# A change to a kernel

A Trainium2 kernel in raw Bass. Each change is traced through the code before it is run; then its result is given, and at the end why.

## The inputs

From the reference program:

~~~python
D_MODEL = 1024
BATCH = 1
SEQ = 256
DEPTH = 2
N_MIXERS = 2
EPS = 1e-6
LRU_WIDTH = 1280
LRU_BLOCKS = 10
LRU_BLOCK_W = LRU_WIDTH // LRU_BLOCKS
LRU_CONV = 4
LRU_C = 8.0
N_HEADS = 16
HEAD_DIM = 64
N_KV = 4
GROUP = N_HEADS // N_KV
N_BRANCH = 3
CMP_BLOCK = 32
CMP_STRIDE = 16
CMP_HIDDEN = 256
SEL_BLOCK = 64
N_SELECT = 8
WINDOW = 512
Q_BLOCK = 64
FORCED_BONUS = 1e4
NEG = -1e30
Q_COLS = N_HEADS * HEAD_DIM
KV_COLS = 2 * N_KV * HEAD_DIM
NSA_IN = Q_COLS + N_BRANCH * KV_COLS + N_BRANCH * N_HEADS
D_FF = 3072
FFN_CONV = 3
GRID_W = 64
CTX_LEN = 256
CONV_W = 512
CONV_K = 31
NA_HEADS = 8
NA_W = NA_HEADS * HEAD_DIM
NA_KH_MAX = 8
NA_KW = 16
NA_QCW = 16
NA_KCW = 32
NA_NCB = GRID_W // NA_QCW
GQA_Q_HEADS = 8
GQA_KV_HEADS = 2
GQA_Q_W = GQA_Q_HEADS * HEAD_DIM
GQA_KV_W = GQA_KV_HEADS * HEAD_DIM
Q_BLOCK_2 = 128
FFN_HIDDEN = ((8 * D_MODEL + 767) // 768) * 256
ROPE_THETA = 10000.0
NEG_2 = -1e30
IN_WIDTH = sum(IN_SPLITS)
_drawn_inputs = setup_inputs
def setup_inputs(seed=0):
    out = dict(first_inputs(seed))
    for name, value in second_inputs(seed + 1).items():
        if name != "x":
            out[name + "_2"] = value
    return out
def setup_inputs(seed=0):
    import zlib
    import numpy as np
    out = dict(_drawn_inputs(seed))
    spreads = {}
    factors = {'lru_gate_b': 3.116,
     'nsa_cmp_b1': 8.0,
     'ffn_conv_b': 3.666,
     'b_mod_2': 4.288,
     'norm1_g_2': 6.2,
     'norm2_g_2': 2.696,
     'conv_b_2': 8.0,
     'conv_ln_g_2': 6.082,
     'conv_ln_b_2': 8.0,
     'na_rpb_2': 8.0,
     'q_norm_g_2': 8.0,
     'k_norm_g_2': 8.0}
    for name, (base, spread) in spreads.items():
        noise = np.random.default_rng([zlib.crc32(name.encode()), seed]).standard_normal(out[name].shape)
        drawn = base * np.exp(spread * noise) if base else spread * noise
        out[name] = __import__('jax').numpy.asarray(drawn.astype(out[name].dtype))
    for name, factor in factors.items():
        out[name] = (out[name] * factor).astype(out[name].dtype)
    return out
~~~

## The kernel

This version passes the check below. Parts that the changes do not touch are left out, as marked.

~~~python
import itertools
import numpy as np
import concourse.bass as bass
from concourse import mybir
from contextlib import ExitStack
F32 = mybir.dt.float32
F32R = mybir.dt.float32r
ALU = mybir.AluOpType
ACT = mybir.ActivationFunctionType
AX = mybir.AxisListType.X
P = 128
D = 1024
KD = D // P
S = 256
S2 = 2 * S
# ... lines 16 to 21 left out
KF1 = FF1 // P
# ... lines 23 to 32 left out
KC = CW // P
# ... lines 34 to 38 left out
NEG = -1e30
TILES = 32
HALF = TILES // 2
SLOTS = 4
JOB = 8
SPLITS = 4
AHEAD = SPLITS - 1
# ... lines 46 to 51 stand in the diff
        where[name] = at
        at += n
    where["end"] = at
    return where
PARAM = columns([
    ("lru_g", KD), ("nsa_g", KD), ("ffn_g", 2 * KD), ("final_g", KD), ("norm1", 2 * KD), ("norm2", 2 * KD),
    ("final2", KD), ("lru_cw", KL * CONV_L), ("lru_cb", KL), ("gate_b", 2 * KL), ("a_param", KL),
    ("ffn_cw", 2 * KF1 * CONV_F), ("ffn_cb", 2 * KF1), ("cmp_b1", 4), ("cmp_pos", 2 * HALF),
# ... lines 60 to 67 left out
DOTS_AT = {"ffn_out0": (0, 2, 4), "cmp": (0, 1), "nsa_out": (0, 3), "ffn_out1": (0,), "gates00": (1, 2, 3, 6), "gates01": (1, 2, 3, 6), "gates02": (1, 2, 3, 6),
           "mlp_in0a": (4, 5, 8, 9, 12, 13, 16, 17), "mlp_out0a": (0, 1, 2, 3, 4),
# ... lines 70 to 135 left out
USED, _c = {}, [0] * 8
for _name, _uses in BANKS:
    USED[_name] = list(_c)
    _c = [a + b for a, b in itertools.zip_longest(_c, _uses, fillvalue=0)]
def out_bank(stage, m):
    if stage == "out1":
        return (m + 4) % 8, 0
    return ((m + 6) % 8, 0) if stage == "lru_out" else (m % 4, m // 4)
HIDDEN, _c = {}, 0
for _name, _chunks in ([("ffn0", KF1), ("ffn1", KF1)] + [(f"mlp{_l}{_p}", _n) for _l in range(DEPTH) for _p, _n in (("a", 2 * HALF_A), ("b", 2 * HALF_B))]):
    HIDDEN[_name] = _c
    _c += _chunks
class Count:
    def __init__(self, base=0):
        self.base, self.k, self.per, self.n = base, 0, 0, None
    def next(self, k=1):
        if self.n is None:
            self.base += k
            return self.base
        self.k += k
        return self.n * self.per + (self.base + self.k)
    def enter(self, per):
        self.per = per
    def at(self, n):
        self.n, self.k = n, 0
    def leave(self, steps):
        assert self.k == self.per, (self.k, self.per)
        self.base += self.per * steps
        self.n = None
def steps(eng, count, *counts, peel=0):
    for c, per in counts:
        c.enter(per)
    turns = count // BODIES
    def body(n):
        for c, _ in counts:
            c.at(n)
    for n in range(peel * BODIES):
        body(n)
        yield n, n % BODIES, n // BODIES
    if turns > peel:
        with eng.Fori(peel, turns) as i:
            for j in range(BODIES):
                n = i * BODIES + j
                body(n)
                yield n, j, i
    for j in range(count - turns * BODIES):
        n = turns * BODIES + j
        body(n)
        yield n, j, turns
    for c, _ in counts:
        c.leave(count)
# ... lines 187 to 210 left out
def program(nc, wstream, params_in, consts_in, rpb_in, c_in, x_in, out):
    ctx = ExitStack()
    with ctx:
        def sb(name, shape, kind=F32):
            return ctx.enter_context(nc.sbuf_tensor(name, shape, kind))
        def sem(name):
            return ctx.enter_context(nc.semaphore(name))
# ... lines 218 to 225 left out
        ones = sb("ones", [P, P])
        eps = sb("eps", [P, 1])
        rs = sb("rs", [P, S2])
        small = sb("small", [P, 320])
        mods = sb("mods", [P, 2, 48, 2])
        mod_parts = sb("mod_parts", [P, 48, 2, 2])
        gn = sb("gn", [P, 2, 2, KD])
# ... lines 233 to 245 left out
        hid_hi = sb("hid_hi", [P, KF1 * S + 128], F32R)
        hid_lo = sb("hid_lo", [P, KF1 * S + 128], F32R)
        def part(at, *shape):
            n = int(np.prod(shape))
            assert at + n <= ARENA, at + n
            a = arena[:, at:at + n]
            if len(shape) == 2:
                a = a.rearrange("p (a b) -> p a b", b=shape[1])
            if len(shape) == 3:
                a = a.rearrange("p (a b c) -> p a b c", b=shape[1], c=shape[2])
            return a
        def par(name, i=0, n=1):
            return prm[:, PARAM[name] + i:PARAM[name] + i + n]
        def con(name, i, n):
            return cst[:, CONST[name] + i:CONST[name] + i + n]
        ident, rope = (con(n, 0, P) for n in ("ident", "rope"))
        l_y, l_x, l_r, l_i, l_b, l_t = (part(i * KL * S, KL, S) for i in range(6))
        hidden_end = 2 * (KF1 * S + 128)
        f_conv, f_gelu, f_prod = (part(hidden_end + i * 2 * S, 2, S) for i in range(3))
# ... lines 265 to 271 stand in the diff
        n_v = part(6144, 2, 512)
        n_gate = part(7168, 2, 48)
        n_gate_rows = part(5120, S)
        n_blk = part(7264, 32, KV * NCMP)
        n_hid = part(9184, 4, KV * CMPW)
        n_ck = part(9696, KV * NCMP)
        n_cs = part(16672, 2, HEADS * NCMP)
        n_vz = part(10016, HEADS, DH)
        n_pc = part(11040, 2, HEADS * CMPW)
        n_pcT = part(12064, 2, KV, P)
        n_c = (part(14112, D), part(15136, D))
        n_c2 = (part(2048, D), part(2048 + D, D))
# ... lines 284 to 306 left out
        ctx_sum, ctx_one = part(16160, S), part(16160 + S, S)
        ctx_t = part(16160, 2, S)
        s_cm = small[:, 0:16]
        s_cs = small[:, 16:32]
        s_cr = small[:, 32:48]
        s_max = small[:, 48:56]
        s_sum = small[:, 56:64]
# ... lines 314 to 319 stand in the diff
        ps = [banks[:, i, :] for i in range(8)]
        acc, psS, psT, psO = ps, ps[4:6], ps[6], ps[7]
        head_turns, head_sums, key_factor = (ps[4], ps[5]), ps[6], ps[3]
        score_pairs, turn_pair, out_banks = (banks[:, 4:6, :], banks[:, 2:4, :]), banks[:, 6:8, :], (ps[0], ps[1])
        cmp_scores = [ps[q][:, 0:HEADS * NCMP] for q in range(2)]
        nav_banks = (0, 1, 6, 7)
        landed = [sem(f"landed{s}") for s in range(SLOTS)]
        raw_used = sem("raw_used")
        weights_rounded, weights_ready, weights_used = (sem(n) for n in ("weights_rounded", "weights_ready", "weights_used"))
        pool_written = sem("pool_written")
        params_landed, x_landed, rpb_landed, ctx_landed = sem("params_landed"), sem("x_landed"), sem("rpb_landed"), sem("ctx_landed")
        acc_full = [sem(f"acc_full{b}") for b in range(8)]
        acc_free = [sem(f"acc_free{b}") for b in range(8)]
        squares_ready, sums_ready, root_ready = (sem(n) for n in ("squares_ready", "sums_ready", "root_ready"))
        h_rounded = sem("h_rounded")
        token_summed, second_mean, token_inverted, root_spread = (sem(n) for n in ("token_summed", "second_mean", "token_inverted", "root_spread"))
        squares_gained, gained_summed = sem("squares_gained"), sem("gained_summed")
        ctx_squared, ctx_mean, ctx_root, ctx_root_ready = (sem(n) for n in ("ctx_squared", "ctx_mean", "ctx_root", "ctx_root_ready"))
        ctx_gain_ready, ctx_scaled, ctx_full, ctx_h_ready = (sem(n) for n in ("ctx_gain_ready", "ctx_scaled", "ctx_full", "ctx_h_ready"))
        squares_summed, mean_ready = sem("squares_summed"), sem("mean_ready")
        x_summed, x_mean, first_tap = sem("x_summed"), sem("x_mean"), sem("first_tap")
        gate_scaled, token_roots, root_inverted = sem("gate_scaled"), sem("token_roots"), sem("root_inverted")
        scaled_ready, h_ready = sem("scaled_ready"), sem("h_ready")
        act_tile_ready = sem("act_tile_ready")
        dve_tile_ready = sem("dve_tile_ready")
        pe_aux_full, pe_aux_free = sem("pe_aux_full"), sem("pe_aux_free")
        operand_ready = sem("operand_ready")
        act_operand_ready = sem("act_operand_ready")
        score_full, score_max, prob_exp, prob_ready = (sem(n) for n in ("score_full", "score_max", "prob_exp", "prob_ready"))
        turned_full, turned_ready, o_full, o_free = (sem(n) for n in ("turned_full", "turned_ready", "o_full", "o_free"))
        dve_step, act_step, pool_step = sem("dve_step"), sem("act_step"), sem("pool_step")
        c_landed, c_ready, mod_summed, c_copied = sem("c_landed"), sem("c_ready"), sem("mod_summed"), sem("c_copied")
        rpb_ready = sem("rpb_ready")
        head_summed, head_rooted, head_spread, head_turned = (sem(n) for n in ("head_summed", "head_rooted", "head_spread", "head_turned"))
        rope_step = sem("rope_step")
        ones_ready, consts_landed = sem("ones_ready"), sem("consts_landed")
        conv_done, ln_summed = sem("conv_done"), sem("ln_summed")
# ... lines 357 to 362 stand in the diff
        block = ctx.enter_context(nc.Block())
        def split_jobs(one):
            def ahead(stage, g, turn=0):
                job = FIRST_JOB[stage] + g
                per = BODIES * TILES // JOB
                if isinstance(turn, int):
                    job, turn = job + per * turn, 0
                    if job + AHEAD > RUN_LAST[job]:
                        return
                one(job + AHEAD, turn)
# ... lines 373 to 380 left out
        def _(sp):
# ... lines 382 to 385 left out
            def free(v, turn):
                o = v - SLOTS
                if HALF_KIND[o] == SPLIT:
                    sp.wait_ge(weights_ready, turn * (SLOTS * HALF // JOB) + (LAST_JOB[o] + 1))
                elif HALF_KIND[o] == DIRECT:
                    sp.wait_ge(raw_used, turn * SLOTS + (PLACE[o] + 1))
# ... lines 392 to 423 left out
        def _(pool):
            for e in range(2):
                nc.gpsimd.memset(mod_parts[:, :, e, :], 0.0).then_inc(pool_written, 1)
            pstep = Count()
            def split_hidden(stage, units, products, hidden, N):
                for n, j, i in steps(pool, units, (pstep, 2)):
                    for e in range(2):
                        hi, lo = (v[:, bass.ds(n * 2 + e, 1), :].rearrange("p a b -> p (a b)")[:, 0:N] for v in hidden)
                        pool.wait_ge(acc_free[2 + e], n + (USED[stage][2 + e] + 1))
                        nc.gpsimd.tensor_copy(hi, products[:, e, 0:N]).then_inc(pool_step, 1)
                        pool.wait_ge(pool_step, pstep.next())
                        nc.gpsimd.tensor_tensor(lo, products[:, e, 0:N], hi.bitcast(F32), ALU.subtract).then_inc(pool_written, 1)
# ... lines 436 to 451 left out
            def both_sums():
                for m in range(KD):
                    if m < KD - 1:
# ... lines 455 to 458 left out
                        if m == 0:
                            add = nc.gpsimd.tensor_copy(gained_sum, gained[:, 0, :])
                        else:
                            pool.wait_ge(gained_summed, m)
                            add = nc.gpsimd.tensor_tensor(gained_sum, gained_sum, gained[:, m % 2, :], ALU.add)
# ... lines 464 to 493 left out
            for l in range(DEPTH):
# ... lines 495 to 503 left out
                def add_chunks(total, tiles):
                    for c in range(1, KC):
                        add = nc.gpsimd.tensor_tensor(total, tiles[:, 0, 0:N] if c == 1 else total, tiles[:, c, 0:N], ALU.add)
# ... lines 507 to 521 left out
        def _(pe):
            state = {"release": None, "closing": None, "h": h_at[S]}
            squares, hr, taken = Count(), Count(), Count()
            summed, inverted = Count(2), Count()
            oper, aoper = Count(), Count()
            jobs_done = Count()
            def mm(*a, **k):
                ins = nc.tensor.matmul(*a, **k)
                if state["release"]:
                    ins.then_inc(state["release"], 1)
                state["release"], state["closing"] = state["closing"], None
                return ins
# ... lines 534 to 578 left out
            def plain_root(N):
                token_root(N, [(part(17152, N), part(17152 + 2 * N, N))], [2 * q for q in range(N // P)])
# ... lines 581 to 592 left out
            def dual_unit(banks, stage, N, per, ctx_done=None):
                width = 3
                M = S if ctx_done else N
                ws = ctx_done or [job(stage, m) for m in range(width)]
                if not ctx_done:
                    for m in range(width):
                        free(banks, m, 0)
                for k in range(KD):
                    pe.wait_ge(h_ready, hr.next(per))
                    for m in range(width):
                        ins = product(acc[m][:, 0:M], ws[m](k), h_(k, 0, M), k == 0, k == KD - 1)
                        if k == KD - 1:
                            ins.then_inc(acc_full[m], 1)
                            job_done()
                w = job(stage, width)
                free(banks, width, 0)
                for k in range(KD):
                    ins = product(acc[width][:, 0:N], w(k), h_(k, 0, N), k == 0, k == KD - 1)
                ins.then_inc(acc_full[width], 1)
                job_done()
            def gemm_group(banks, stage, u, n, N=S, first=0, between=None, first_job=None):
                for m in range(4):
                    w = job(stage, m, u) if first_job is None else job(stage, first_job + m)
                    free(banks, m, n)
                    for k in range(KD):
                        if first and m == 0:
                            pe.wait_ge(h_ready, hr.next(first))
                        ins = product(acc[m][:, 0:N], w(k), h_(k, 0, N), k == 0, k == KD - 1)
                    ins.then_inc(acc_full[m], 1)
                    job_done()
                    if between:
                        between(m)
# ... lines 625 to 724 left out
            def softmax(layer=None, begun=0, after={}):
                jobs = attention_jobs(layer)
                pairs = len(jobs) // 2
                base = jobs_done.base
                for v in range(pairs + 3):
                    if begun <= v < pairs:
                        score_pair(layer, v)
                    if v >= 4 and v % 2 == 0:
# ... lines 733 to 760 left out
                        for n in range(last + 1):
                            for p in range(2):
                                val, pr, first = terms[p][n]
# ... lines 764 to 888 left out
            def dual(l):
# ... lines 890 to 926 left out
                def turn(c):
                    src = a_gq[:, c, :] if c < 4 else a_gk
                    bank = c if c < 4 else 0
                    pe.wait_ge(acc_free[bank], USED[f"gq{l}" if c < 4 else f"gkv{l}"][bank] + 1)
# ... lines 931 to 933 left out
                def head_squares():
                    for b in range(4):
                        tok = slice(b * P, (b + 1) * P)
# ... lines 937 to 940 left out
                def spread_key():
                    pe.wait_ge(operand_ready, oper.next())
                    pe.wait_ge(acc_free[3], USED[f"nav{l}"][3])
# ... lines 944 to 956 left out
                def in_nav(j):
                    if j == 2:
                        spread_key()
                    if j == 3:
                        pe.wait_ge(rotated, 6 * (l + 1))
                        pe.wait_ge(acc_free[2], USED[f"nav{l}"][2])
# ... lines 963 to 966 left out
                pe.wait_ge(o_free, jobs_done.base // 4)
                def conv_sums(n):
                    def between(m):
# ... lines 970 to 977 left out
                    return between
                for br in range(3):
                    for n in range(2):
                        gemm_group(f"gates{l}{br}", f"gates{l}{br}", n, n, N=N, between=conv_sums(n) if br == 0 else None)
# ... lines 982 to 987 left out
                                pe.wait_ge(branch_split, (3 * l + br) * KC + k + 1)
                            ins = product(acc[m % 4][:, 0:N], w(m % 2 * KC + k), [branch_hi[N][:, k, 0:N], branch_lo[br][:, k, 0:N]],
                                          k == 0, k == KC - 1)
                        ins.then_inc(acc_full[m % 4], 1)
                        if m % 2:
                            job_done()
                if l:
# ... lines 995 to 1007 stand in the diff
            plain_root(S)
        @block.scalar
        def _(act):
            tiles, scaled_c, jobs_done, sums, tokens = (Count() for _ in range(5))
            cen = Count()
            def full(stage, b, n):
                act.wait_ge(acc_full[b], n + (USED[stage][b] + 1))
            def freed(stage, b, n):
                act.wait_ge(acc_free[b], n + (USED[stage][b] + 1))
            def go(o, i, f, **k):
                return nc.scalar.activation(o, i, f, **k)
            def root_of(N, bank, width, summed, rows=P):
                act.wait_ge(*summed)
                go(rs[0:rows, 0:N], bank[0:rows, 0:N], ACT.Sqrt, scale=1.0 / width, bias=eps[0:rows, :]).then_inc(root_ready, 1)
            def token_squares(N, ready):
                go(tok[:, 8:9], eps[:], ACT.Sqrt)
                ready(KD - 1)
                go(part(17152 + 2 * N, N), x[:, KD - 1, 0:N], ACT.Square).then_inc(squares_ready, 1)
                act.wait_ge(token_summed, tokens.next())
                go(tok[:, 0:2 * (N // P)], psT[:, 0:2 * (N // P)], ACT.Sqrt, scale=1.0 / D, bias=eps[:]).then_inc(root_ready, 1)
            def shifted(tiles, l, shift, slot=0, mid=None):
                for n, (k, s) in enumerate(tiles):
                    act.wait_ge(scaled_ready, scaled_c.next())
                    go(h_at[S if l else S2][0][:, k, s * S:(s + 1) * S], scaled[:, slot + n % (8 - slot), :], ACT.Identity,
                       bias=mods[:, l, shift + k, s:s + 1]).then_inc(h_rounded, 1)
                    if n == 5 and mid:
                        mid()
            def round_job(job, turn):
                half = JOBS[job][0]
                act.wait_ge(landed[half % SLOTS], turn * 16 + 16 * (half // SLOTS + 1))
                if job >= SPLITS:
                    act.wait_ge(weights_used, turn * (SLOTS * HALF // JOB) + (job - SPLITS + 1))
                go(w_hi[:, job % SPLITS, :], raw_job(job), ACT.Copy).then_inc(weights_rounded, 1)
            ahead, start_run = split_jobs(round_job)
            def after(stage):
                return lambda k: freed(stage, *out_bank(stage, k))
            def copy(stage, b, n, o, i, func=ACT.Copy, **k):
                full(stage, b, n)
                go(o, i, func, **k).then_inc(acc_free[b], 1)
# ... lines 1047 to 1049 left out
            for k in range(KD):
                go(scaled[:, k, :], x[:, k, 0:S], ACT.Square).then_inc(squares_ready, 1)
            round_job(0, 0)
            root_of(S, psO, D, (x_mean, 1))
            for k in range(KD):
                act.wait_ge(scaled_ready, scaled_c.next())
                go(h_at[S][0][:, k, 0:S], scaled[:, k, :], ACT.Copy).then_inc(h_rounded, 1)
# ... lines 1057 to 1061 left out
            def lru_sigmoid(n):
# ... lines 1063 to 1065 left out
                go(l_i[:, n, :], acc[b][:, S:S2], ACT.Sigmoid, bias=par("gate_b", KL + n)).then_inc(acc_free[b], 1)
            for j in range(16):
# ... lines 1068 to 1071 left out
                if j < KL:
                    full("lru_in", j % 4, j // 4)
                    go(l_x[:, j, :], acc[j % 4][:, 0:S], ACT.Identity, scale=par("lru_cw", j * CONV_L + CONV_L - 1),
                       bias=par("lru_cb", j)).then_inc(first_tap, 1)
# ... lines 1076 to 1101 left out
            def ffn(l):
                st = f"ffn_in{l}"
# ... lines 1104 to 1146 left out
            def softmax(layer, after):
                jobs = attention_jobs(layer)
                pairs = len(jobs) // 2
                base = jobs_done.base
                for v in range(pairs + 4):
                    if 2 <= v < pairs + 2:
                        u = v - 2
                        kind, t, _, q = jobs[2 * u]
                        act.wait_ge(turned_full, base // 2 + u + 1)
                        if u >= 2:
                            act.wait_ge(o_full, base // 4 + (u - 2) // 2 + 1)
# ... lines 1158 to 1160 left out
                        go(used_pair(pT[:, (2 * u) % 4:(2 * u) % 4 + 2, :], kind, q), used_pair(turn_pair, kind, q), ACT.Copy).then_inc(turned_ready, 1)
                    if v < pairs:
                        kind, t, _, q = jobs[2 * v]
                        act.wait_ge(score_max, base // 2 + v + 1)
# ... lines 1165 to 1172 left out
                    if v >= 5 and v % 2 == 1:
# ... lines 1174 to 1178 left out
                        go(o[:, t, q * P:(q + 2) * P], out_banks[out_ % 2][:, 0:S], ACT.Copy).then_inc(o_free, 1)
# ... lines 1180 to 1211 left out
            for i in range(4):
                copy("cmp", i % 2, i // 2, n_hid[:, i, :].rearrange("p (g c) -> p g c", c=CMPW)[:, :, 0:NCMP],
                     acc[i % 2][:, 0:KV * NCMP].rearrange("p (g c) -> p g c", c=NCMP), func=ACT.Gelu_apprx_tanh, bias=par("cmp_b1", i))
# ... lines 1215 to 1219 left out
            def both_squares():
                go(tok[:, 12:13], eps[:], ACT.Sqrt)
                after("ffn_out1")(KD - 1)
                go(part(17152 + 2 * S, S), x[:, KD - 1, 0:S], ACT.Square)
                go(last_gained, x[:, KD - 1, 0:S], ACT.Square, scale=par("final_g", KD - 1)).then_inc(squares_ready, 1)
                tokens.next()
                act.wait_ge(second_mean, 1)
                go(tok[:, 0:4], tok[:, 0:4], ACT.Sqrt)
# ... lines 1228 to 1233 stand in the diff
                    token_squares(S2, after("mlp_out0b"))
                shifted([(k, 0) for k in range(KD)], l, 0, mid=lambda: ahead(f"in{l}", 0))
                go(tok[:, 15:16], eps[:], ACT.Sigmoid)
                for n in range(2):
                    for m in range(4):
                        if n + m:
                            ahead(f"in{l}", 4 * n + m)
                        if m >= 2:
                            e = m - 2
                            act.wait_ge(acc_free[e], USED[f"conv_in{l}"][e] + n)
                            copy(f"conv_in{l}", m, n, s_p[:, e, 0:N], acc[m][:, 0:N], func=ACT.Sigmoid)
                    if l:
                        shifted([(k, 1) for k in range(4 * n, 4 * n + 4)], l, 0, slot=4)
                for m in range(4):
                    ahead(f"in{l}", 8 + m)
                    if m < 2:
                        act.wait_ge(acc_free[m], USED[f"conv_in{l}"][m] + 2)
# ... lines 1251 to 1264 left out
                for m in range(4):
                    ahead(f"in{l}", 18 + m)
                    copy(f"nak{l}", m, 0, a_nak[:, m, :], acc[m][:])
                    if m == 2:
                        act.wait_ge(head_summed, l + 1)
                        go(head_root[:, 0:8 * (N // P)], head_sums[:, 0:8 * (N // P)], ACT.Sqrt, scale=1.0 / DH, bias=eps[:])
                        go(head_root[:, 32:40], head_sums[:, 32:40], ACT.Sqrt, scale=1.0 / DH, bias=eps[:]).then_inc(head_rooted, 1)
# ... lines 1272 to 1279 left out
                def branch_round(br):
                    if br == 0:
                        act.wait_ge(o_free, jobs_done.base // 4)
# ... lines 1283 to 1286 left out
                    for c in range(KC):
                        go(branch_hi[N][:, c, 0:N], (a_naq, a_gq, a_cy)[br][:, c, 0:N], ACT.Copy).then_inc(branch_rounded, 1)
                for br in range(3):
                    for n in range(2):
                        for m in range(4):
                            ahead(f"gates{l}{br}", 4 * n + m)
                            copy(f"gates{l}{br}", m, n, a_sig[:, 4 * n + m, 0:N], acc[m][:, 0:N], func=ACT.Sigmoid)
                            if (l, br, n, m) == (0, 0, 0, 0):
                                act.wait_ge(c_landed, 96)
                                for s in range(2):
                                    go(a_c[s], a_c[s], ACT.Silu).then_inc(c_ready, 1)
                            if (n, m) == (0, 1 + (br > 0)):
                                branch_round(br)
                            if (br, n, m) == (0, 1, 0):
                                for c in range(KC):
                                    act.wait_ge(centred, cen.next())
                                    go(ln_sq[:, c, 0:N], a_cy[:, c, 0:N], ACT.Square).then_inc(act_operand_ready, 1)
                            if (br, n, m) == (1, 0, 0):
                                root_of(N, psO, CW, (ln_summed, l + 1))
                    if br == 1:
                        for c in range(KC):
                            act.wait_ge(centred, cen.next())
                            go(a_cy[:, c, 0:N], a_cy[:, c, 0:N], ACT.Silu, scale=par("ln_g", l * KC + c),
                               bias=par("ln_b", l * KC + c)).then_inc(act_operand_ready, 1)
                    if br < 2:
                        for g in range(4):
                            ahead(f"branch{l}{br}", g)
                for m in range(KD):
                    freed(f"branch{l}2", m % 4, m // 4)
# ... lines 1316 to 1336 stand in the diff
                        ahead(f"mlp_out{l}{p}", g)
            for l in range(DEPTH):
                dual(l)
            token_squares(S, after("mlp_out1b"))
        @block.vector
        def _(dve):
            V = nc.vector
            step, roots, at, sums, aux, turn_c, jobs_done, rounded, hn, spreads = (Count() for _ in range(10))
            def link(ins):
                ins.then_inc(dve_step, 1)
                dve.wait_ge(dve_step, step.next())
            def full(stage, b, n):
                dve.wait_ge(acc_full[b], n + (USED[stage][b] + 1))
            def inverse(N):
                dve.wait_ge(root_ready, roots.next())
                link(V.reciprocal(rs[:, 0:N], rs[:, 0:N]))
            def spread_root():
                dve.wait_ge(root_ready, roots.next())
                V.reciprocal(tok[:, 0:8], tok[:, 0:8]).then_inc(token_inverted, 1)
                dve.wait_ge(root_spread, spreads.next())
            def h_tiles(tiles, gain, root, to, bias=None, slot=0, mid=None):
                h_hi, h_lo = to
                slots = 8 - slot
                for n in range(len(tiles) + 2):
                    if n < len(tiles):
                        k, s = tiles[n]
                        c = slice(s * S, (s + 1) * S)
                        if n >= slots:
                            dve.wait_ge(h_ready, hn.base + n - slots + 1)
                        V.scalar_tensor_tensor(out=scaled[:, slot + n % slots, :], in0=x[:, k, c], scalar=gain(k, s), in1=root[:, c],
                                               op0=ALU.mult, op1=ALU.mult).then_inc(scaled_ready, 1)
                    if n >= 2:
                        k, s = tiles[n - 2]
                        c = slice(s * S, (s + 1) * S)
                        dve.wait_ge(h_rounded, rounded.next())
                        t, hi = scaled[:, slot + (n - 2) % slots, :], h_hi[:, k, c].bitcast(F32)
# ... lines 1373 to 1376 left out
                        ins.then_inc(h_ready, 1)
# ... lines 1378 to 1380 left out
            def rest_job(job, turn):
                dve.wait_ge(weights_rounded, turn * (SLOTS * HALF // JOB) + (job + 1))
                V.tensor_tensor(w_lo[:, job % SPLITS, :], raw_job(job), w_hi[:, job % SPLITS, :].bitcast(F32),
                                ALU.subtract).then_inc(weights_ready, 1)
# ... lines 1385 to 1409 left out
            def scaled_lo(k, gain):
                dve.wait_ge(h_rounded, rounded.next())
# ... lines 1412 to 1521 left out
            def ffn(l):
                st = f"ffn_in{l}"
# ... lines 1524 to 1556 left out
            def score_top(layer, v):
                jobs, base = attention_jobs(layer), jobs_done.base
# ... lines 1559 to 1570 left out
                if kind == "na" and q < 2:
                    for p in range(2):
                        head = 2 * t + p
                        bias = a_rpb[:, head * 6 + 2 - 2 * q:head * 6 + 6 - 2 * q, :].rearrange("p a b -> p (a b)")
# ... lines 1575 to 1632 left out
            for kv in range(2):
                for g in range(2):
                    ahead("nsa_kv", 4 + 2 * kv + g)
                for m in range(2 * kv, 2 * kv + 2):
                    full("nsa_kv", m, 1)
                    V.tensor_tensor(n_k[:, m // 2, m % 2, :], acc[m][:, 0:S], rs[:, 0:S], ALU.mult).then_inc(acc_free[m], 1)
                if kv == 1:
                    ahead("nsa_gate", 0)
                    full("nsa_gate", 2, 0)
                    V.tensor_tensor(acc[2][0:48, 0:S], acc[2][0:48, 0:S], rs[0:48, 0:S], ALU.mult).then_inc(gate_scaled, 1)
# ... lines 1643 to 1654 left out
            for m in range(2):
                dve.wait_ge(acc_free[m], USED["cmp"][m] + 2)
# ... lines 1657 to 1661 left out
            def cmp_top(q):
# ... lines 1663 to 1671 left out
                V.tensor_tensor(sc3, sc3, s_cm.unsqueeze(2).broadcast_to([P, HEADS, NCMP]), ALU.subtract).then_inc(dve_tile_ready, 1)
            def cmp_scale(q):
                sc3 = n_cs[:, q, :].rearrange("p (h c) -> p h c", c=NCMP)
                dve.wait_ge(act_tile_ready, at.next())
# ... lines 1676 to 1679 left out
                V.tensor_tensor(n_pc[:, q, :].rearrange("p (h c) -> p h c", c=CMPW)[:, :, 0:NCMP], sc3,
                                con("cmp_mask", q * NCMP, NCMP).unsqueeze(1).broadcast_to([P, HEADS, NCMP]), ALU.mult).then_inc(operand_ready, 1)
                dve.wait_ge(operand_ready, KL + 1 + q + 1)
            def cmp_values():
                full("cmp2", 7, 0)
# ... lines 1685 to 1693 left out
                    V.tensor_copy(n_pcT[:, q, :, :].rearrange("p g k -> p (g k)"), ps[q][:]).then_inc(pe_aux_free, 1)
            cmp_top(0)
            score_scale(None, 0)
            cmp_scale(0)
            cmp_top(1)
            cmp_values()
            cmp_scale(1)
# ... lines 1701 to 1709 stand in the diff
                        gains(0, 1)
                    b, n = out_bank(stage, m)
                    full(stage, b, n)
                    for s in range(N // S):
                        o = x[:, m, s * S:(s + 1) * S]
                        ins = V.scalar_tensor_tensor(out=o, in0=acc[b][:, s * S:(s + 1) * S], scalar=mods[:, l, gate + m, s:s + 1], in1=o,
                                                     op0=ALU.mult, op1=ALU.add)
                    ins.then_inc(acc_free[b], 1)
            def dual_tiles(tiles, which, l, slot=0, mid=None):
                h_tiles(tiles, lambda k, s: gn[:, which, s, k:k + 1], psO, h_at[S if l else S2], lambda k, s: mods[:, l, 24 * which + k, s:s + 1], slot, mid)
            def both_roots():
                dve.wait_ge(token_summed, 1)
                link(V.tensor_scalar(tok[:, 0:4], psT[:, 0:4], 1.0 / D, EPS, ALU.mult, ALU.add))
                link(V.reciprocal(tok[:, 8:12], tok[:, 0:4]))
                V.tensor_tensor(tok[:, 4:8], tok[:, 8:12], psT[:, 4:8], ALU.mult).then_inc(second_mean, 1)
                dve.wait_ge(root_ready, roots.next())
                link(V.reciprocal(tok[:, 0:8], tok[:, 0:8]))
                V.tensor_tensor(tok[:, 4:8], tok[:, 4:8], tok[:, 0:4], ALU.mult).then_inc(token_inverted, 1)
                dve.wait_ge(root_spread, spreads.next())
            def dual(l):
# ... lines 1730 to 1744 left out
                V.tensor_tensor(a_rpb, a_rpb, con("na_mask", 0, GRID).unsqueeze(1).broadcast_to([P, 48, GRID]), ALU.add).then_inc(rpb_ready, 1)
# ... lines 1746 to 1751 left out
                def first_taps(half):
                    for c in (2 * half, 2 * half + 1):
                        V.tensor_scalar(cy[:, c, 0:ns, :], a_u3[:, c, 0:ns, 0:S], par("conv_w", (l * KC + c) * CONV_K), par("conv_b", l * KC + c),
                                        ALU.mult, ALU.add).then_inc(dve_step, 1)
# ... lines 1756 to 1761 left out
                for n in range(2):
                    if n:
                        ahead(f"in{l}", 4 * n)
                        if l == 0:
                            for e in range(2):
                                dve.wait_ge(acc_free[e], USED[f"conv_in{l}"][e] + 1)
# ... lines 1768 to 1774 left out
                    for e in range(2):
# ... lines 1776 to 1780 left out
                        dve.wait_ge(acc_free[2 + e], USED[f"conv_in{l}"][2 + e] + n + 1)
# ... lines 1782 to 1793 left out
                def rotate(c):
# ... lines 1795 to 1799 left out
                    V.tensor_tensor(src, src, rs[:, 0:S], ALU.add).then_inc(rotated, 1)
                    dve.wait_ge(rotated, 6 * l + c + 1)
                at_tap = 0
                for g in range(16):
# ... lines 1804 to 1806 left out
                    if g == 14:
                        dve.wait_ge(head_rooted, l + 1)
                        V.reciprocal(head_root[:, 0:8 * (N // P)], head_root[:, 0:8 * (N // P)])
                        V.reciprocal(head_root[:, 32:40], head_root[:, 32:40]).then_inc(operand_ready, 1)
# ... lines 1811 to 1824 left out
                for br in range(3):
                    st = f"branch{l}{br}"
                    for g in range(8):
                        ahead(f"gates{l}{br}", g)
                        if (br, g) == (0, 4):
                            dve.wait_ge(pe_aux_full, aux.next())
                            link(V.tensor_scalar(rs[:, 0:N], psT[:, 0:N], 1.0 / CW, None, ALU.mult))
                            for c in range(KC):
                                V.tensor_tensor(a_cy[:, c, 0:N], a_cy[:, c, 0:N], rs[:, 0:N], ALU.subtract).then_inc(centred, 1)
                        if (br, g) == (1, 2):
                            inverse(N)
                            for c in range(KC):
                                V.tensor_tensor(a_cy[:, c, 0:N], a_cy[:, c, 0:N], rs[:, 0:N], ALU.mult).then_inc(centred, 1)
# ... lines 1838 to 1840 left out
                        if g == 3 + (br > 0):
                            for c in range(KC):
                                dve.wait_ge(branch_rounded, (3 * l + br) * KC + c + 1)
                                o = (a_naq, a_gq, a_cy)[br][:, c, 0:N]
                                V.tensor_tensor(branch_lo[br][:, c, 0:N], o, branch_hi[N][:, c, 0:N].bitcast(F32), ALU.subtract).then_inc(branch_split, 1)
                    for m in range(KD + 2 * (br == 2)):
                        if br == 2 and m >= 2:
                            dve.wait_ge(h_rounded, rounded.next())
                            V.tensor_tensor(h_at[N][1][:, m - 2, 0:N], a_y[:, m - 2, 0:N], h_at[N][0][:, m - 2, 0:N].bitcast(F32), ALU.subtract).then_inc(h_ready, 1)
                        if m >= KD:
                            continue
                        full(st, m % 4, m // 4)
                        if m < 4:
                            dve.wait_ge(acc_free[m], USED[f"gates{l}{br}"][m] + 2)
# ... lines 1855 to 1857 left out
                        else:
                            link(V.tensor_tensor(g, a, g, ALU.mult))
                            V.tensor_tensor(o, o, g, ALU.add).then_inc(acc_free[m % 4], 1)
                        if m % 2:
                            ahead(st, m // 2)
                if l == 0:
                    mod_finish(MOD_FIRST["gates00"], MOD_FIRST["mlp_in0a"])
# ... lines 1865 to 1875 stand in the diff
                            ahead(st, 4 * j, i)
                        if l == 0:
                            dots(st, 4 * n, m_c)
                        ahead(st, 4 * j + 1, i)
                        if l == 0:
                            dots(st, 4 * n + 1, m_c)
                        for e in range(2):
                            ahead(st, 4 * j + 2 + e, i)
                            full(st, 2 + e, n)
                            dve.wait_ge(acc_free[e], n + (USED[st][e] + 1))
                            product(f"mlp{l}{p}", n, e, m_prod[:, e, 0:N], m_silu[:, e, 0:N], acc[2 + e][:, 0:N])
                    if (l, p) == (0, "a"):
                        mod_finish(MOD_FIRST["mlp_in0a"], 24)
                    dual_residual(f"mlp_out{l}{p}", l, 40, N, 2 * units)
            for l in range(DEPTH):
                dual(l)
            spread_root()
# ... lines 1893 to 1946 left out
        for part in parts:
# ... lines 1948 to 1975 left out
        for b, (name, at) in enumerate((("w_na_out_2", 1), ("w_gqa_out_2", 2), ("w_conv_out_2", 0))):
# ... lines 1977 to 2036 left out
~~~

## The check

Each version is built for the chip and then run in the instruction-level simulator with its race detector on. The run must end, and the outputs must be finite and agree with the reference within bounds. A version can fail by a data race, a semaphore race, a deadlock, NaN or inf, wrong values, a read of memory that it has not written, or a refusal by the build. The simulator fills memory that was never written with NaN and refuses most reads of bytes that still belong to an earlier tile.

## Change 1, to the kernel above

~~~diff
--- before.py
+++ after.py
@@ -46,6 +46,7 @@
 BODIES = 2
 HALF_A, HALF_B = 6, 5
 DEPTH = 2
+SHIFTED = S + 2
 def columns(parts):
     at, where = 0, {}
     for name, n in parts:
@@ -265,7 +266,8 @@
         m_silu, m_prod = (part(hidden_end + i * 2 * S2, 2, S2) for i in range(2))
         f_out = part(0, KD, S)
         f_hidden = [v[:, 0:KF1 * S].rearrange("p (c t) -> p c t", t=S) for v in (hid_hi, hid_lo)]
-        m_hidden = {n: [v[:, at:at + KF1 * S].rearrange("p (c t) -> p c t", t=S2) for v in (hid_hi, hid_lo)] for n, at in ((S, 0), (S2, 16))}
+        m_hidden = {S: f_hidden, S2: [v[:, 16:16 + KF1 * S].rearrange("p (c t) -> p c t", t=S2) for v in (hid_hi, hid_lo)]}
+        gained_h = [v[:, KF1 * S // 2:KF1 * S].rearrange("p (k t) -> p k t", k=KD) for v in (hid_hi, hid_lo)]
         n_q = part(0, KD, S)
         n_kc = part(2048, 2, KV, S)
         n_k = part(4096, 2, KV // 2, S)
@@ -314,6 +316,7 @@
         s_rec = small[:, 64:72]
         sca = small[:, 92:132]
         rs_token = small[:, 200:204]
+        shift_out = small[:, 224:228]
         tok = small[:, 208:224]
         head_root = small[:, 148:188]
         banks = ctx.enter_context(nc.psum_tensor("ps", [P, 8, 512], F32))
@@ -357,6 +360,7 @@
         decay_ready, pads_ready, first_done = sem("decay_ready"), sem("pads_ready"), sem("first_done")
         rotated, centred = sem("rotated"), sem("centred")
         ln_added = sem("ln_added")
+        mlp_mean, gate_rooted = sem("mlp_mean"), sem("gate_rooted")
         blocks_ready = sem("blocks_ready")
         branch_rounded, branch_split = sem("branch_rounded"), sem("branch_split")
         out_ready, out_stored = sem("out_ready"), sem("out_stored")
@@ -995,13 +999,23 @@
                     latents_out("out1")
                 else:
                     hidden_out("out0", KD, h_at[N], N, lambda k: pe.wait_ge(h_ready, hr.next()))
-                plain_root(N)
+                    plain_root(N)
+                def mean_between(m):
+                    if m == 0:
+                        pe.wait_ge(squares_summed, summed.next())
+                        mm(psO[:, 0:S], ones[:], part(17152, S), start=True, stop=False)
+                        pe.wait_ge(squares_ready, squares.next())
+                        mm(psO[:, 0:S], ones[:], part(17152 + 2 * S, S), start=False, stop=True).then_inc(mlp_mean, 1)
+                if l:
+                    state["h"] = gained_h
                 for p, units in (("a", HALF_A), ("b", HALF_B)):
                     for n, j, i in steps(pe, units, peel=int(p == "a")):
-                        if p == "a" and isinstance(n, int) and n == 0:
-                            dual_unit(f"mlp_in{l}a", f"mlp_in{l}a", N, N // S)
+                        opening = p == "a" and isinstance(n, int) and n == 0
+                        if opening and not l:
+                            dual_unit("mlp_in0a", "mlp_in0a", N, N // S)
                         else:
-                            gemm_group(f"mlp_in{l}{p}", f"mlp_in{l}{p}", n, n, N=N)
+                            gemm_group(f"mlp_in{l}{p}", f"mlp_in{l}{p}", n, n, N=SHIFTED if l else N,
+                                       first=int(opening), between=mean_between if opening else None)
                     hidden_out(f"mlp_out{l}{p}", 2 * units, m_hidden[N], N, lambda k: hidden_there(f"mlp{l}{p}", k))
             for l in range(DEPTH):
                 dual(l)
@@ -1228,6 +1242,7 @@
                 go(tok[:, 4:8], tok[:, 4:8], ACT.Sqrt, scale=1.0 / D, bias=eps[:]).then_inc(root_ready, 1)
             def dual(l):
                 N = S2 if l == 0 else S
+                rooted_ = Count()
                 if l == 0:
                     both_squares()
                 else:
@@ -1316,21 +1331,41 @@
                     go(h_at[N][0][:, m, 0:N], a_y[:, m, 0:N], ACT.Copy).then_inc(h_rounded, 1)
                     if m % 2 == 0:
                         ahead(f"branch{l}2", m // 2)
+                def gained_hi(m):
+                    freed("out1", *out_bank("out1", m))
+                    if m == 0:
+                        go(gained_h[0][:, :, S:SHIFTED], mods[:, 1, 24:24 + KD, 0].unsqueeze(2).broadcast_to([P, KD, 2]), ACT.Copy)
+                    go(gained_h[0][:, m, 0:S], x[:, m, 0:S], ACT.Copy, scale=gn[:, 1, 0, m:m + 1]).then_inc(h_rounded, 1)
                 for g in range(KD * KD // JOB):
                     ahead(f"out{l}", g)
                     if (l, g) == (0, 1):
                         act.wait_ge(c_landed, 112)
                         go(m_c[0], m_c[0], ACT.Silu).then_inc(c_ready, 1)
-                token_squares(N, after(f"out{l}"))
-                shifted([(k, s) for k in range(KD) for s in range(N // S)], l, 24, mid=lambda: ahead(f"mlp_in{l}a", 0, 0))
+                    if l and g:
+                        gained_hi(g - 1)
+                if l:
+                    go(tok[:, 8:9], eps[:], ACT.Sqrt)
+                    gained_hi(KD - 1)
+                    go(part(17152 + 2 * S, S), x[:, KD - 1, 0:S], ACT.Square).then_inc(squares_ready, 1)
+                else:
+                    token_squares(N, after(f"out{l}"))
+                    shifted([(k, s) for k in range(KD) for s in range(N // S)], l, 24, mid=lambda: ahead(f"mlp_in{l}a", 0, 0))
                 for p, units in (("a", HALF_A), ("b", HALF_B)):
                     st = f"mlp_in{l}{p}"
-                    for n, j, i in steps(act, units, peel=int(p == "a") if l else units // BODIES):
+                    for n, j, i in steps(act, units, (rooted_, 2), peel=int(p == "a") if l else units // BODIES):
                         for e in range(2):
-                            if not (p == "a" and isinstance(n, int) and n + e == 0):
+                            if l or not (p == "a" and isinstance(n, int) and n + e == 0):
                                 ahead(st, 4 * j + e, i)
+                            if l and p == "a" and isinstance(n, int) and n + e == 0:
+                                root_of(S, psO, D, (mlp_mean, 1))
+                                go(tok[:, 9:10], eps[:], ACT.Silu)
                             act.wait_ge(acc_free[2 + e], n + USED[st][2 + e])
-                            copy(st, e, n, m_silu[:, e, 0:N], acc[e][:, 0:N], func=ACT.Silu)
+                            turn = rooted_.next()
+                            if l:
+                                act.wait_ge(gate_rooted, turn)
+                                go(m_silu[:, e, 0:S], acc[e][:, 0:S], ACT.Silu, bias=shift_out[:, e:e + 1]).then_inc(acc_free[e], 1)
+                            else:
+                                copy(st, e, n, m_silu[:, e, 0:N], acc[e][:, 0:N], func=ACT.Silu)
                         for e in range(2):
                             ahead(st, 4 * j + 2 + e, i)
                     for g in range(2 * units):
@@ -1701,9 +1736,18 @@
             softmax(begun=2, after={2: cmp_turned})
             residual("nsa_out", run="ffn_in1", gain=lambda k: par("ffn_g", KD + k))
             ffn(1)
+            def gained_lo(m):
+                dve.wait_ge(h_rounded, rounded.next())
+                hi, lo = (v.bitcast(F32) if i == 0 else v for i, v in enumerate(gained_h))
+                if m == 0:
+                    V.tensor_tensor(lo[:, :, S:SHIFTED], mods[:, 1, 24:24 + KD, 0].unsqueeze(2).broadcast_to([P, KD, 2]), hi[:, :, S:SHIFTED], ALU.subtract)
+                V.scalar_tensor_tensor(out=lo[:, m, 0:S], in0=x[:, m, 0:S], scalar=gn[:, 1, 0, m:m + 1], in1=hi[:, m, 0:S],
+                                       op0=ALU.mult, op1=ALU.subtract).then_inc(h_ready, 1)
             def dual_residual(stage, l, gate, N, chunks):
                 for m in range(KD):
                     out_jobs(stage, chunks, m)
+                    if stage == "out1" and m:
+                        gained_lo(m - 1)
                     dots(stage, m, m_c)
                     if (stage, m) == ("mlp_out0b", KD - 1):
                         mod_finish(24, 48)
@@ -1865,11 +1909,37 @@
                 hn.base += KD
                 gains(1, l)
                 dual_residual(f"out{l}", l, 16, N, KD)
-                spread_root()
-                dual_tiles([(k, s) for k in range(KD) for s in range(N // S)], 1, l, mid=lambda: ahead(f"mlp_in{l}a", 0, 0))
+                if l:
+                    gained_lo(KD - 1)
+                    hn.base += KD
+                else:
+                    spread_root()
+                    dual_tiles([(k, s) for k in range(KD) for s in range(N // S)], 1, l, mid=lambda: ahead(f"mlp_in{l}a", 0, 0))
+                def unit_rooted(st, n, j, i):
+                    for e in range(2):
+                        ahead(st, 4 * j + e, i)
+                        if st == "mlp_in1a" and isinstance(n, int) and n + e == 0:
+                            dve.wait_ge(root_ready, roots.next())
+                            V.reciprocal(rs[:, 0:S], rs[:, 0:S]).then_inc(root_inverted, 1)
+                            dve.wait_ge(root_inverted, 3)
+                        full(st, e, n)
+                        V.tensor_copy(shift_out[:, e:e + 1], acc[e][:, S:S + 1])
+                        V.tensor_tensor(acc[e][:, 0:S], acc[e][:, 0:S], rs[:, 0:S], ALU.mult).then_inc(gate_rooted, 1)
+                    for e in range(2):
+                        ahead(st, 4 * j + 2 + e, i)
+                        full(st, 2 + e, n)
+                        V.tensor_copy(shift_out[:, 2 + e:3 + e], acc[2 + e][:, S:S + 1])
+                        link(V.tensor_tensor(acc[2 + e][:, 0:S], acc[2 + e][:, 0:S], rs[:, 0:S], ALU.mult))
+                        dve.wait_ge(acc_free[e], n + (USED[st][e] + 1))
+                        dve.wait_ge(pool_written, n * 2 + (HIDDEN[f"mlp1{st[-1]}"] + e + 1))
+                        V.scalar_tensor_tensor(out=m_prod[:, e, 0:S], in0=acc[2 + e][:, 0:S], scalar=shift_out[:, 2 + e:3 + e], in1=m_silu[:, e, 0:S],
+                                               op0=ALU.add, op1=ALU.mult).then_inc(acc_free[2 + e], 1)
                 for p, units in (("a", HALF_A), ("b", HALF_B)):
                     st = f"mlp_in{l}{p}"
-                    for n, j, i in steps(dve, units, peel=int(p == "a") if l else units // BODIES):
+                    for n, j, i in steps(dve, units, (step, 2 * l), peel=int(p == "a") if l else units // BODIES):
+                        if l:
+                            unit_rooted(st, n, j, i)
+                            continue
                         if (l, p, n) == (0, "a", 1):
                             dve.wait_ge(c_ready, 7)
                         if not (p == "a" and isinstance(n, int) and n == 0):
~~~

### Trace

**Step 1. Hunks in order.**
1. `SHIFTED = S + 2` = 258.
2. `m_hidden[S]` becomes `f_hidden`. A new `gained_h` takes columns 3072:6144 of `hid_hi` and `hid_lo`, as [KD, 384].
3. `shift_out = small[:, 224:228]`.
4. New semaphores `mlp_mean` and `gate_rooted`.
5. PE: in layer 1 `plain_root` goes, `mean_between` writes `psO` (bank 7), and `mlp_in1a/b` run through `gemm_group` at N=258 on `gained_h`.
6. ACT: `rooted_`, `gained_hi`, `root_of` inside unit 0, Silu with `bias=shift_out`.
7. DVE: `gained_lo` inside `out1`, `unit_rooted` in place of `product`, and `step` entered with 2*l per unit.

**Step 2. Algebra.** Before, h = x·gn·root + shift. Now acc[:, t] = W·(x·gn) for t < 256, and acc[:, 256] = W·shift. DVE multiplies by `rs`, then ACT adds column 256 as bias and DVE adds it as the scalar. The gain `gn[:, 1, 0, m]` and shift `mods[:, 1, 24+m, 0]` are those of `dual_tiles(…, 1, l)` and `shifted(…, l, 24)`. The same values result.

**Step 3. Does `gained_h` collide with hidden chunks?** KF1 = 3072/128 = 24, so KF1·S = 6144. The upper half is 3072 columns over 8 rows, 384 each, of which 258 are used. Half a writes 6·2 = 12 chunks of 256, columns 0..3071. Half b has 10 chunks, 0..2559 if indexed by `n * 2 + e` from zero, as `split_hidden` does. Neither reaches 3072, so PE can still read `gained_h` in half b.

Layer 0's hidden data (16..6159) and any branch operands there have been read before `out1`. `gained_hi(0)` waits for `freed("out1", ...)`, which follows a PE matmul of `out1`, and the Trainium skill's TensorE page says matmuls complete in program order. `h_at[S]` must be disjoint from these columns, because the FFN fills hidden chunks there while its input is still being read.

**Step 4. Who writes `gained_h` before PE reads it?** ACT writes the hi shift columns and row 0, then increments `h_rounded`. DVE waits, writes the lo shift columns and row 0, then increments `h_ready`. In both cases the increment sits on the later instruction of an in-order engine. Eight `h_rounded` meet eight `rounded.next()`, and eight `h_ready` meet `hr.next(1)` over k=0..7 in m=0. `hn.base += KD` keeps the DVE count in line.

ACT now reads `gn`. `gains(1, l)` precedes `dual_residual` on DVE, and the `acc_free` increment ACT waits for comes later on DVE, so the read is ordered.

**Step 5. Can `out1` deadlock through the interleaving?** At g=1 ACT rounds job 4 after use of job 0, then waits for DVE's residual 0. DVE has done `out_jobs` for m=0 and needs only PE. At m=1 DVE takes job 4, which ACT rounded before `gained_hi(0)`, then waits for `h_rounded`. Middle trip m=4: ACT rounds job 7 after use of job 3, then runs `gained_hi(3)`, and DVE follows in that order. Last: `gained_hi(7)` and `gained_lo(7)` follow the loops. The body of `latents_out` is left out, but nothing printed closes a cycle.

**Step 6. The mean.** After m=0 PE waits for `squares_summed` and `squares_ready`. ACT issues the latter after `gained_hi(7)`, which needs no `mlp_in1a` result. The sums read are `part(17152, S)` and `part(17152 + 2 * S, S)`, the pair `plain_root(S)` named. `psO` is bank 7, which `out1` used at m=3 since (3+4)%8 = 7. `free` for m=0 of `mlp_in1a` waits for bank 0, which DVE frees at m=4 of `out1`, after it read bank 7 at m=3, so there is no bank conflict.

The skipped `plain_root`, `token_squares` and `spread_root` remove the PE, ACT and DVE sides of the token semaphores together. `roots` still takes one per `root_ready`, now from `root_of`.

**Step 7. Unit 0 by hand.** ACT: `ahead(st, 0)`, wait `mlp_mean` 1, root into `rs`. DVE: `ahead(st, 0)`, wait `root_ready`, reciprocal, `root_inverted` 3, full bank 0, copy column 256, scale, `gate_rooted` 1. ACT: Silu, `acc_free[0]`. For e=1, ACT's `ahead(st, 1)` follows its first Silu, which needs only DVE's first scale; DVE's `ahead(st, 1)` then finds its rounded job. Banks 2 and 3 follow without a back edge. The call formerly in `mid` is made once, by `if l or`.

**Step 8. Is 3 the right value of `root_inverted`?** The earlier increments are in lines left out. The wait needs exactly two before it: fewer would hang, more would leave the reciprocal unordered with its read. The printed lines do not contradict two; the point stays open.

**Step 9. Loop counts.** `gate_rooted` gets 2 per unit. ACT waits n·2+1 and n·2+2, so half a ends at 12 and half b at 22. `dve_step` in layer 1 gets two `link` calls per unit, matching `(step, 2 * l)`. In layer 0 per is 0, so any `link` inside the body would break `leave`. `product` stood in layer 1's `Fori` without an entered `step`, so it has none. `mod_finish` comes after the loop. The body of `dots` is left out.

**Step 10. `unit_rooted` hazards.** `m_prod` reuse: `pool_written` has 2 memsets, then HIDDEN chunks. The previous unit's chunk e is 2 + HIDDEN + 2(n−1) + e + 1, the coded wait. `m_silu` reuse waits for `acc_free[2 + e]`. `shift_out[e]` is rewritten only after full bank e, which follows ACT's release. The pointer scalar `shift_out[2 + e]` is read after `link` waits on a later DVE instruction, which covers the copy that wrote it.

**Step 11. Operand legality.** Each DVE instruction has one PSUM tensor input. A PSUM write is fp32, and 258 columns fit a 512-column bank. `shift_out` 224:228 lies after `tok` (208:224), within 320. The scale of the ACT Copy is a [P,1] operand, which ACTIVATE accepts. The second mean matmul may carry a weight release as well as `mlp_mean`; ordinary group-ending matmuls also add `acc_full` to the result of `mm`, though whether the two increments coincide there is not printed.

**Step 12. Weighing.** No fault follows from the printed lines. The open points are the `root_inverted` constant and `link` inside `dots`. The riskiest new access is PE reading `gained_h` while Pool writes hidden chunks; it closes because half a ends at column 3071 and `gained_h` starts at 3072. The forecast is a pass.

Verdict before the run: it passes the check (chance of passing: 77 in 100).

### Result

The version passed the check. It also gave the right result on a Trainium2 chip.

## Why change 1 passed

A near version failed with a data race:

~~~text
RaceCondition: Single-core race (core 0)
READ(ps) without proper synchronization with prior op WRITE(ps) which is DVE instruction #2324, but this READ is only synchronized with DVE instructions through #2321.
Prior Instruction I-20103 : DVE TensorTensor out=[dt.float32@ps_set+1024:[[4096, 128], [1, 256]]] in=[dt.float32@ps_set+1024:[[4096, 128], [1, 256]], dt.float32@rs_set:[[512, 128], [1, 256]]] op=AluOpType.mult  update:S[dve_step]++1
[cut]
~~~

From that version to this one:

~~~diff
--- before.py
+++ after.py
@@ -1920,5 +1920,7 @@
                         ahead(st, 4 * j + e, i)
                         if st == "mlp_in1a" and isinstance(n, int) and n + e == 0:
-                            inverse(S)
+                            dve.wait_ge(root_ready, roots.next())
+                            V.reciprocal(rs[:, 0:S], rs[:, 0:S]).then_inc(root_inverted, 1)
+                            dve.wait_ge(root_inverted, 3)
                         full(st, e, n)
                         V.tensor_copy(shift_out[:, e:e + 1], acc[e][:, S:S + 1])
~~~

The fragile point is the `dve_step` tally in `unit_rooted`. `steps(dve, units, (step, 2 * l), ...)` allots two `link` calls per layer-1 unit, and `Count.next` returns `self.n * self.per + (self.base + self.k)`.

The near version called `inverse(S)` in unit 0 of `mlp_in1a`. With its `link`, unit 0 made three increments, with waits base+1, base+2 and base+3. Unit 1 then waits for base+3 after its first `link`, though that increment makes base+4. The wait is already met by unit 0's last increment. `leave` asserts only the last unit's `k`, which is 2, so the build does not object.

The message fits. The prior write is the multiply into `ps_set+1024`, bank 2, that updates `dve_step`. The read is likely the `scalar_tensor_tensor` that takes `acc[2 + e]` as `in0`; the cut message does not name it.

The passing lines put the reciprocal on `root_inverted` and wait for 3, so the wait still covers the reciprocal while `step` keeps exactly two per unit. The rule comes from the code's counter. The Trainium skill's VectorE page explains why the wait is needed: consecutive DVE instructions are not safe for read-after-write without a semaphore. The chip run was right for this version; no chip run of the near version is shown.

The trace in hindsight. The forecast was right. Step 9 decided it: two `link` calls per unit against `(step, 2 * l)`. One claim there is false: "any `link` inside the body would break `leave`". `at` resets `k` for each unit, so `leave` checks only the last unit. An extra `link` in an earlier unit builds and shortens later waits, as the near version did.

Step 8's doubt about 3 is settled for the simulator: the run ended without a race. Step 5 leaned on the left-out bodies of `latents_out` and `out_jobs`, and step 6 on the left-out code that increments `squares_summed`. Step 3 inferred that `h_at[S]` is disjoint and assumed the chunk index of half b; the pass is consistent with both.

To carry over. When a once-only operation is put into the first unit of a loop whose semaphore targets are computed from a fixed count per unit, check that it adds no increment to that semaphore, and do not rely on an end assertion that sees only the last unit.
